# A change to a kernel

A Trainium2 kernel in Tile. Each change is traced through the code before it is run; then its result is given, and at the end why.

## The inputs

From the reference program:

~~~python
D_MODEL = 2048
BATCH = 1
SEQ = 256
DEPTH = 2
CHUNK = 64
N_MEM = 256
N_BRANCH = 4
BRANCH_WIDTH = D_MODEL // 4
HEAD_DIM = 128
N_HEADS = BRANCH_WIDTH // HEAD_DIM
IDX_HEADS = 8
IDX_DIM = 64
TOPK_MAX = 256
Q_BLOCK = 128
ROPE_BASE = 10000.0
EPS = 1e-6
W = BRANCH_WIDTH
SPLIT_SIZES = (W, W, W, W, IDX_HEADS * IDX_DIM, IDX_DIM, IDX_HEADS,
               W, W, W, W,
               W, W, W, W,
               W, W,
               N_BRANCH * D_MODEL)
IN_WIDTH = sum(SPLIT_SIZES)
kernel_name = 'hybrid_dsa_retnet_hgrn2_gated_block'
_drawn_inputs = setup_inputs
def setup_inputs(seed: int = 0) -> dict:
    key = jax.random.key(seed)
    ks = jax.random.split(key, 12)
    x = jax.random.normal(ks[0], (BATCH, SEQ, D_MODEL), jnp.float32)
    mem = jax.random.normal(ks[1], (BATCH, N_MEM, D_MODEL), jnp.float32)
    norm_g = 1.0 + 0.02 * jax.random.normal(ks[2], (DEPTH, D_MODEL), jnp.float32)
    w_in = jax.random.normal(ks[3], (DEPTH, D_MODEL, IN_WIDTH), jnp.float32) * D_MODEL ** -0.5
    qk_norm_g = 1.0 + 0.02 * jax.random.normal(ks[4], (DEPTH, 4, HEAD_DIM), jnp.float32)
    ret_norm_g = 1.0 + 0.02 * jax.random.normal(ks[5], (DEPTH, N_HEADS, HEAD_DIM), jnp.float32)
    hgrn_norm_g = 1.0 + 0.02 * jax.random.normal(ks[6], (DEPTH, N_HEADS, HEAD_DIM), jnp.float32)
    lb_logits = 0.5 * jax.random.normal(ks[7], (DEPTH, N_HEADS, HEAD_DIM), jnp.float32)
    w_mem_kv = jax.random.normal(ks[8], (DEPTH, D_MODEL, 2 * W), jnp.float32) * D_MODEL ** -0.5
    w_branch = jax.random.normal(ks[9], (DEPTH, N_BRANCH, W, D_MODEL), jnp.float32) * W ** -0.5
    w_out = jax.random.normal(ks[10], (DEPTH, D_MODEL, D_MODEL), jnp.float32) * D_MODEL ** -0.5
    return {'x': x, 'mem': mem, 'norm_g': norm_g, 'w_in': w_in, 'qk_norm_g': qk_norm_g,
            'ret_norm_g': ret_norm_g, 'hgrn_norm_g': hgrn_norm_g, 'lb_logits': lb_logits,
            'w_mem_kv': w_mem_kv, 'w_branch': w_branch, 'w_out': w_out}
def setup_inputs(seed=0):
    import zlib
    import numpy as np
    out = dict(_drawn_inputs(seed))
    spreads = {}
    factors = {'qk_norm_g': 8.0, 'ret_norm_g': 5.241, 'hgrn_norm_g': 5.611}
    for name, (base, spread) in spreads.items():
        noise = np.random.default_rng([zlib.crc32(name.encode()), seed]).standard_normal(out[name].shape)
        drawn = base * np.exp(spread * noise) if base else spread * noise
        out[name] = jnp.asarray(drawn.astype(out[name].dtype))
    for name, factor in factors.items():
        out[name] = (out[name] * factor).astype(out[name].dtype)
    return out
~~~

## The kernel

This version passes the check below. Parts that the changes do not touch are left out, as marked.

~~~python
from collections import deque
from contextlib import ExitStack
import numpy as np
import concourse.bass as bass
import concourse.tile as tile
from concourse import mybir
from concourse._compat import with_exitstack
F32 = mybir.dt.float32
F32R = mybir.dt.float32r
U8 = mybir.dt.uint8
AF = mybir.ActivationFunctionType
OP = mybir.AluOpType
AX = mybir.AxisListType
DM, S, L, W, NH, HD, CH = 2048, 256, 2, 512, 4, 128, 64
NIH, NID, TOPK = 8, 64, 64
EPS = 1e-6
ISQ = HD ** -0.5
NEG, TAKEN, BETWEEN = -3.0e38, -3.3e38, -3.1e38
O_AQ, O_AK, O_AV, O_AZ, O_QI, O_KI = 0, 512, 1024, 1536, 2048, 2560
O_BQ, O_BK, O_BV, O_BZ = 2632, 3144, 3656, 4168
O_CF, O_CI, O_CQ, O_CZ = 4680, 5192, 5704, 6216
O_MQ, O_MZ, O_G = 6728, 7240, 7752
INW = O_G + 4 * DM
BR_ORDER = (2, 0, 3, 1)
CHUNKS = (
    [(O_CF, 512), (O_CQ, 512), (O_CI, 512), (O_CZ, 512)]
    + [(O_QI, 256), (O_QI + 256, 328), (O_AQ, 512), (O_AK, 512), (O_AV, 512), (O_AZ, 512)]
    + [(O_MQ, 512), (O_MZ, 512), (O_BQ, 512), (O_BK, 512), (O_BV, 512), (O_BZ, 512)]
    + [(O_G + n * DM + d * 512, 512) for d in range(4) for n in BR_ORDER]
)
CHUNK_AT, _o = {}, 0
for _c, _n in CHUNKS:
    CHUNK_AT[_c] = _o
    _o += DM * _n
assert _o == DM * INW
C_ID, C_D, C_COS, C_SIN, C_LEV = 0, 32, 32 + 1536, 32 + 1536 + 256, 32 + 1536 + 512
QUADS, FROM = (2, 8), (0, 1, 2, 0, 1, 0)
C_END = C_LEV + 16 + 48 * len(QUADS)
def shape_constants():
    c = np.zeros((128, C_END), np.float32)
    s = np.arange(128) % 32
    c[:, C_ID:C_ID + 32] = s[:, None] == np.arange(32)[None, :]
    log_g = np.log1p(-np.exp2(-5.0 - np.arange(NH)))
    t = np.arange(S)
    dist = np.abs(t[None, :] - t[:, None])
    seen = (t[:, None] // CH) <= (t[None, :] // CH)
    dec = np.where(seen[:, None, :], np.exp(log_g[None, :, None] * dist[:, None, :]), 0.0) * ISQ
    c[:, C_D:C_D + 1024] = dec[:128].reshape(128, 1024)
    c[:, C_D + 1024:C_D + 1536] = dec[128:, :, 128:].reshape(128, 512)
    inv = np.float32(10000.0) ** (-np.arange(0, HD, 2, dtype=np.float32) / np.float32(HD))
    ang = t.astype(np.float32)[:, None] * inv[None, :]
    cos, sin = np.cos(ang), np.sin(ang)
    for i in range(2):
        r = slice(128 * i, 128 * i + 128)
        c[:, C_COS + 128 * i:C_COS + 128 * i + 128] = np.concatenate([cos[r], cos[r]], 1)
        c[:, C_SIN + 128 * i:C_SIN + 128 * i + 128] = np.concatenate([-sin[r], sin[r]], 1)
    c[:, C_LEV:C_LEV + 16] = s[:, None] == 2 * np.arange(16)[None, :]
    for i, m in enumerate(QUADS):
        at, block = np.divmod(np.arange(48), 6 * m)
        start = 4 * m * at + m * np.array(FROM)[block // m]
        c[:, C_LEV + 16 + 48 * i:C_LEV + 64 + 48 * i] = (s[:, None] >= start) & (s[:, None] < start + m)
    return c
class Task:
    def __init__(self, steps):
        self.steps, self.done, self.value, self.ready = steps, False, None, 0.0
    def step(self, account=None):
        if account:
            account.touched = 0.0
        try:
            moved = next(self.steps) is not BLOCKED
        except StopIteration as e:
            self.done, self.value, moved = True, e.value, True
        if account and moved:
            self.ready = account.touched + MARGIN
        return moved
class Account:
    def __init__(self):
        self.at, self.touched, self.table = dict(te=0.0, ve=0.0, ac=0.0, po=0.0), 0.0, None
    def add(self, engine, cost, behind=()):
        start = max([self.at["te"]] + [self.at[e] for e in behind] + [self.at[engine]])
        self.at[engine] = start + cost
        self.touched = max(self.touched, self.at[engine])
    def late(self):
        return max(self.at["ve"], self.at["ac"]) - self.at["te"]
class Counted:
    def __init__(self, engine, name, account):
        self.engine, self.name, self.account = engine, name, account
    def cost(self, op, args, kw):
        n = max([int(np.prod(a.shape[1:])) for a in (*args, *kw.values()) if isinstance(a, bass.AP)] + [8])
        if self.name == "po":
            return 600 if op == "dma_start" else 1700 + n
        if self.name == "ve":
            return 155 + (1.4 if op == "copy_predicated" else 1.05) * n
        func, table = kw.get("func", args[2] if op == "activation" and len(args) > 2 else None), 0
        if func in (AF.Exp, AF.Sigmoid) and func != self.account.table:
            self.account.table, table = func, 1300
        return 215 + 0.8 * n + table + (200 if kw.get("accum_out") is not None else 0)
    def __getattr__(self, op):
        call = getattr(self.engine, op)
        def counted(*args, **kw):
            self.account.add(self.name, self.cost(op, args, kw))
            return call(*args, **kw)
        return counted
class Array:
    def __init__(self, engine, account):
        self.engine, self.account = engine, account
    def matmul(self, out, w, x, **kw):
        n, k, m = int(np.prod(x.shape[1:])), w.shape[0], w.shape[1]
        if x.dtype == F32R:
            cost = (n + 32) / 2.4
        else:
            cost = (4 * n + 10) / 2.4 * (1.2 if k * m < 128 * 128 else 1.0) * k / 128 * m / 128
        self.account.at["te"] += cost
        self.account.touched = max(self.account.touched, self.account.at["te"])
        return self.engine.matmul(out, w, x, **kw)
BLOCKED = object()
MEM_ORDER = ((0, 0, 0), (1, 0, 0), (0, 0, 1), (1, 0, 1)) + tuple(
    (i, b, j) for b in range(4) for i in range(2 * L) if b or i > 1 for j in range(2))
PAIR_ORDER = ((0, 0), (0, 1), (0, 2), (1, 0), (1, 1), (1, 2), (0, 3), (1, 3))
HALVES = (slice(0, 256), slice(256, 512))
GEN, HL, RAW = 18, 4, 4
MOVES, STEPS, BANKS, WARM = 4, 2, 2, 7
MARGIN, LATE = 500.0, 2500.0
class Stream:
    def __init__(self, account):
        self.account = account
        self.loaded = self.cut = self.used = self.ticks = self.idle = self.banks = 0
        self.owed = self.due = self.sent = 0
        self.raw, self.parts, self.tasks, self.moves = deque(), deque(), [], deque()
    def add(self, steps):
        t = Task(steps)
        self.tasks.append(t)
        return t
    def rest(self, n):
        until = self.ticks + n
        while self.ticks < until:
            yield BLOCKED
    def bank(self):
        while self.banks == BANKS:
            yield BLOCKED
        self.banks += 1
    def free(self):
        self.banks -= 1
    def tick(self, part=1.0):
        self.ticks += part
        self.owed = min(self.owed + MOVES * part, MOVES)
        while self.owed >= 1 and self.moves:
            self.owed -= 1
            self.sent += 1
            self.moves.popleft()(self.sent)
    def pump(self, part):
        self.tick(part)
        self.due = min(self.due + STEPS * part, STEPS)
        for t in list(self.tasks):
            if self.due < 1 or self.account.late() > LATE:
                break
            if self.account.at["te"] >= t.ready:
                self.due -= t.step(self.account)
            if t.done:
                self.tasks.remove(t)
# ... lines 161 to 173 left out
def gemm_plan(wmem, win, wbr, wout):
    p = []
    def add(src, off, n, nb=4):
        p.extend((src, off + b * 512 * n, n) for b in range(nb))
    p.extend((wmem, i * DM * 512 + b * 512 * 512, 512) for b in range(4) for i in range(2 * L))
    def pair(*at):
        p.extend((src, off + b * 512 * 512, 512) for (src, off), b in ((at[i], b) for i, b in PAIR_ORDER))
# ... lines 181 to 191 left out
    return p
def wait_for(box, key):
    while key not in box:
        yield BLOCKED
    return box[key]
@with_exitstack
def trunk(ctx: ExitStack, tc: tile.TileContext, x, xt, memt, ng, qkg, hg, lbl, win, wmem, wbr, wout,
# ... lines 199 to 201 left out
    te, sy = Array(nc.tensor, account), nc.sync
    ve, ac, po = (Counted(e, n, account) for e, n in ((nc.vector, "ve"), (nc.scalar, "ac"), (nc.gpsimd, "po")))
    cst = ctx.enter_context(tc.tile_pool(name="cst", bufs=1))
    wpool = ctx.enter_context(tc.tile_pool(name="wpool", bufs=HL))
    gen = ctx.enter_context(tc.tile_pool(name="gen", bufs=GEN))
    xtp = ctx.enter_context(tc.tile_pool(name="xtp", bufs=8))
    sml = ctx.enter_context(tc.tile_pool(name="sml", bufs=24))
    psg = ctx.enter_context(tc.tile_pool(name="psg", bufs=2, space=bass.MemoryType.PSUM))
    psb = ctx.enter_context(tc.tile_pool(name="psb", bufs=2, space=bass.MemoryType.PSUM))
    def G(shape, name, dt=F32):
        return gen.tile(shape, dt, tag="g", name=name)
    def SM(n, name):
        return sml.tile([128, n], F32, tag="s", name=name)
    def PB(name):
        return psb.tile([128, 1024], F32, tag="pb", name=name)
    def dram(t, off, pitch, n):
        return bass.AP(tensor=t.tensor, offset=t.offset + off, ap=[[pitch, 128], [1, n]])
    xs = cst.tile([128, 2, DM], F32, name="xs")
    csb = cst.tile([128, C_END], F32, name="csb")
    msb = cst.tile([128, C_END - C_LEV], U8, name="msb")
    ones = cst.tile([128, 32], F32, name="ones")
    ngs = cst.tile([128, L, 16], F32, name="ngs")
    qks = cst.tile([128, L, 4], F32, name="qks")
    hgs = cst.tile([128, 2, W], F32, name="hgs")
    lbs = cst.tile([128, L, NH], F32, name="lbs")
    nhalf = cst.tile([128, 1], F32, name="nhalf")
# ... lines 228 to 231 left out
    stream = Stream(account)
    def load(pieces=((0, 4),)):
        src, off, n = plan[stream.loaded]
        raw = wpool.tile([128, 4, n], F32, tag="raw", name="raw", bufs=RAW)
        stream.loaded += 1
        stream.raw.append((raw, n))
        def part(a, b, u=slice(0, n)):
            if u.stop - u.start < n:
                sy.dma_start(raw[:, a, u], dram(src, off + a * n + u.start, 4 * n, u.stop - u.start))
            else:
                sy.dma_start(raw[:, a:b, :].rearrange("p k n -> p (k n)"), dram(src, off + a * n, 4 * n, (b - a) * n))
# ... lines 243 to 245 left out
    def half(n):
        hi = wpool.tile([128, 2, n], F32R, tag="hi", name="whi")
        lo = wpool.tile([128, 2, n], F32R, tag="lo", name="wlo")
        stream.parts.append((hi, lo))
        stream.cut += 1
        return hi, lo
    def cut_piece(hi, lo, r):
        ac.copy(hi, r)
        account.at["ve"] = max(account.at["ve"], account.at["ac"])
        ve.tensor_sub(lo, r, hi.bitcast(F32))
    def split_weights():
        raw, n = stream.raw[0]
        j = stream.cut % 2
        hi, lo = half(n)
        cut_piece(hi, lo, raw[:, 2 * j:2 * j + 2, :])
        if j:
            next_load()
    def next_load():
        stream.raw.popleft()
        if stream.loaded < len(plan):
            load()
    def gemms(lhs, outs, n, names, tail=False, order=None, then=None):
        tiles = [psg.tile([128, 2, 512], F32, tag="pg", name=name) for name in names[:2]]
# ... lines 269 to 298 left out
        return rows if tail else tiles
    def gemm(lhs, src, off, n, name, tail=False):
        return gemms(lhs, [(src, off)], n, [name], tail)[0]
    def split(src, pool, tag, name):
        hi = pool.tile([128, 4, 256], F32R, tag=tag, name=name + "h")
        lo = pool.tile([128, 4, 256], F32R, tag=tag, name=name + "l")
        ac.copy(hi, src)
        ve.tensor_sub(lo, src, hi.bitcast(F32))
        return hi, lo
    def split_scaled(src, g, pool, tag, name):
        hi = pool.tile([128, 4, 256], F32R, tag=tag, name=name + "h")
        lo = pool.tile([128, 4, 256], F32R, tag=tag, name=name + "l")
        for k in range(4):
            ac.activation(hi[:, k, :], src[:, k, :], AF.Copy, scale=g[:, k:k + 1])
            ve.scalar_tensor_tensor(lo[:, k, :], src[:, k, :], g[:, k:k + 1], hi.bitcast(F32)[:, k, :],
                                    op0=OP.mult, op1=OP.subtract)
        return hi, lo
    def mean(ss, n, scale, name):
        v = SM(n, name + "v")
        ve.tensor_scalar(v, ss, scale, EPS, op0=OP.mult, op1=OP.add)
        return v
    def root(v, n, name):
        r = SM(n, name + "r")
        po.tensor_tensor(r, v, nhalf.to_broadcast([128, n]), op=OP.pow)
        return r
    def rsq(ss, n, scale, name):
        v = mean(ss, n, scale, name)
        yield from stream.rest(1)
        return root(v, n, name)
    def fold(cuts, nb, name):
        inner = G([128, nb, 128], name + "i")
        at = 0
        for shape, src in cuts:
            n = int(np.prod(shape))
            part = inner[:, at:at + n, :]
            if len(shape) == 2:
                part = part.rearrange("p (a b) c -> p a b c", a=shape[0])
            ve.transpose(part, src)
            at += n
        yield from stream.rest(1)
        whole = G([128, nb, 128], name)
        def move(q, a, b):
            q.dma_start(whole[b, :, a], inner[a, :, b])
        cut = [slice(32 * i, 32 * i + 32) for i in range(4)]
        left = [(a, b) for a in cut for b in cut]
        def moved(i):
            move((po, sy)[i % 2], *left.pop())
        stream.moves.extend([moved] * 16)
        while left:
            yield BLOCKED
        yield from stream.rest(3)
        return whole
    def transposed(src, name):
        u = yield from fold([((4, 2), src.rearrange("p t (h c) -> p h t c", h=4))], 8, name)
        return u.rearrange("p (h t) c -> p h (t c)", h=4)
    def evac(ps, rs, name, n=512):
        u = G([128, 2, n], name)
        for t in range(2):
            if rs is None:
                ac.copy(u[:, t, :], ps[:, t, :n])
            else:
                ac.activation(u[:, t, :], ps[:, t, :n], AF.Copy, scale=rs[:, t:t + 1])
        return u
    def bc(a, n):
        return a[:, :, None].to_broadcast([128, a.shape[1], n])
    def normed_t(ps, rs, g, name):
        u = evac(ps, rs, name + "u")
        def turn():
            sq = G([128, 2, 512], name + "sq")
            ac.activation(sq, u, AF.Square)
            yield
            ss = SM(8, name + "ss")
            ve.reduce_sum(ss, sq.rearrange("p t (h d) -> p (t h) d", h=4), axis=AX.X)
            r = yield from rsq(ss, 8, 1.0 / HD, name)
            yield
            qn = u.rearrange("p t (h d) -> p (t h) d", h=4)
            ve.tensor_mul(qn, qn, bc(r, HD))
            yield
            pt = yield from transposed(u, name + "pt")
            ac.activation(pt, pt, AF.Copy, scale=g)
            return pt
        return turn()
    def gate_path(ps, rs, name):
        sg = G([128, 2, 512], name + "sg")
        zs = G([128, 2, 512], name + "zs")
        for t in range(2):
            ac.activation(sg[:, t, :], ps[:, t, :], AF.Sigmoid, scale=rs[:, t:t + 1])
            ve.scalar_tensor_tensor(zs[:, t, :], ps[:, t, :], rs[:, t:t + 1], sg[:, t, :],
                                    op0=OP.mult, op1=OP.mult)
        return zs
    def branch_t(y, name):
        u = yield from transposed(y, name + "pt")
        return split(u, gen, "g", name)
    def head_norm(ps, zs, g, name):
        v = ps.rearrange("p (a d) -> p a d", a=8)
        zg = G([128, 2, 512], name + "zg")
        ve.tensor_tensor(zg, zs, g[:, None, :].to_broadcast([128, 2, W]), op=OP.mult)
        sq = G([128, 8, 128], name + "sq")
        ac.activation(sq, v, AF.Square)
        yield
        ss = SM(8, name + "ss")
        ve.reduce_sum(ss, sq, axis=AX.X)
        r = yield from rsq(ss, 8, 1.0 / HD, name)
        yield
        y1 = G([128, 8, 128], name + "y1")
        ve.tensor_mul(y1, v, bc(r, HD))
        stream.free()
        y = G([128, 2, 512], name + "y")
        ve.tensor_tensor(y, y1.rearrange("p (t h) d -> p t (h d)", t=2), zg, op=OP.mult)
        yield
        return (yield from branch_t(y, name))
    def attend(box, names, keys, name):
        qt = yield from wait_for(box, names[0])
        kt = yield from wait_for(box, names[1])
        masks = None
        if names[4] is not None:
            masks = yield from wait_for(box, names[4])
        y = G([128, 2, 512], name + "y")
        for t in range(2):
            nk = keys[t]
            nb = nk // 128
            yield from stream.bank()
            lg = PB(f"{name}lg{t}")[:, :4 * nk].rearrange("p (h s) -> p h s", h=4)
            for h in range(4):
                te.matmul(lg[:, h, :], qt[:, h, t * 128:t * 128 + 128], kt[:, h, :nk], start=True, stop=True)
            yield
            if masks is not None:
                lm = G([128, 4, nk], f"{name}lm{t}")
                ve.tensor_add(lm, lg, masks[t][:, None, :].to_broadcast([128, 4, nk]))
                lg = lm
                stream.free()
            mx = SM(4, f"{name}mx{t}")
            ve.reduce_max(mx, lg, axis=AX.X)
            nm = SM(4, f"{name}nm{t}")
            ve.tensor_scalar(nm, mx, -ISQ, None, op0=OP.mult)
            yield
            p = G([128, 4, nk], f"{name}p{t}")
            sm = SM(4, f"{name}sm{t}")
            for h in range(4):
                ac.activation(p[:, h, :], lg[:, h, :], AF.Exp, bias=nm[:, h:h + 1], scale=ISQ,
                              accum_out=sm[:, h:h + 1])
                if h == 1:
                    yield
            if masks is None:
                stream.free()
            yield
            rc = SM(4, f"{name}rc{t}")
            ve.reciprocal(rc, sm)
            pt = yield from fold([((4 * nb,), p.rearrange("p h (b s) -> p (h b) s", b=nb))], 4 * nb, f"{name}pT{t}")
            pt = pt.rearrange("p (h b) s -> p h (b s)", h=4)
            v = yield from wait_for(box, names[2])
            yield
            yield from stream.bank()
            ov = PB(f"{name}ov{t}")[:, :512].rearrange("p (h d) -> p h d", h=4)
            for h in range(4):
                for b in range(nb):
                    te.matmul(ov[:, h, :], pt[:, h, b * 128:b * 128 + 128], v[:, b, h * 128:h * 128 + 128],
                              start=b == 0, stop=b == nb - 1)
            yield
            on = G([128, 4, 128], f"{name}on{t}")
            ve.tensor_mul(on, ov, bc(rc, HD))
            stream.free()
            zs = yield from wait_for(box, names[3])
            ve.tensor_tensor(y[:, t, :], on.rearrange("p h d -> p (h d)"), zs[:, t, :], op=OP.mult)
            yield
        yield
        return (yield from branch_t(y, name))
    def selection(qi0, qi1, name):
        wv = SM(16, name + "w").rearrange("p (t h) -> p t h", t=2)
        ve.tensor_scalar(wv, qi1[:, :, 320:328], NIH ** -0.5, None, op0=OP.mult)
        kk = G([128, 2, 2, 64], name + "kk")
        ac.copy(kk, qi1[:, :, None, 256:320].to_broadcast([128, 2, 2, 64]))
        yield
        kit = yield from fold([((2,), kk.rearrange("p t a d -> p t (a d)"))], 2, name + "kt")
        kit = kit.rearrange("p t s -> p (t s)")
        qit = yield from fold([((2, 2), u[:, :, :256].rearrange("p t (b c) -> p b t c", b=2)) for u in (qi0, qi1)],
                              8, name + "qt")
        qit = qit.rearrange("p (b t) s -> p b (t s)", b=4)
        masks = []
        for t in range(2):
            nk = 128 * (t + 1)
            per = 1024 // nk
            sc = G([128, nk], f"{name}sc{t}")
            for g in range(8 // per):
                yield
                yield from stream.bank()
                ps = PB(f"{name}rp{t}{g}").rearrange("p (h s) -> p h s", h=per)
                for h in range(g * per, g * per + per):
                    j = (h % 2) * (per // 2) + (h % per) // 2
                    q = slice((h % 2) * 64, (h % 2) * 64 + 64)
                    te.matmul(ps[:, j, :], qit[q, h // 2, t * 128:t * 128 + 128], kit[q, :nk],
                              start=True, stop=True)
                rl = G([128, per, nk], f"{name}rl{t}{g}")
                ac.activation(rl, ps, AF.Relu, scale=NID ** -0.5)
                stream.free()
                for h in range(g * per, g * per + per):
                    j = (h % 2) * (per // 2) + (h % per) // 2
                    if h == 0:
                        ve.tensor_scalar(sc, rl[:, j, :], wv[:, t, h:h + 1], None, op0=OP.mult)
                    else:
                        ve.scalar_tensor_tensor(sc, rl[:, j, :], wv[:, t, h:h + 1], sc, op0=OP.mult, op1=OP.add)
            ve.memset(sc[0:64, nk - 64:nk], NEG)
            m8 = [SM(8, f"{name}m8{t}{i}") for i in range(2)]
            for i in range(TOPK // 8):
                yield
                ve.max(m8[i % 2], sc)
                ve.match_replace(sc, m8[i % 2], sc, TAKEN)
            mk = G([128, nk], f"{name}mk{t}")
            ve.tensor_scalar(mk, sc, BETWEEN, -1.0e30, op0=OP.is_gt, op1=OP.mult)
            masks.append(mk)
        return masks
    def rope_t(ps, rs, name):
        a = G([128, 2, 512], name + "a")
        b = G([128, 2, 512], name + "b")
        def rotate(t):
            pv = ps[:, t, :].rearrange("p (h d) -> p h d", h=4)
            av = a[:, t, :].rearrange("p (h d) -> p h d", h=4)
            bv = b[:, t, :].rearrange("p (h d) -> p h d", h=4)
            ct = csb[:, C_COS + 128 * t:C_COS + 128 * t + 128][:, None, :].to_broadcast([128, 4, 128])
            st = csb[:, C_SIN + 128 * t:C_SIN + 128 * t + 128][:, None, :].to_broadcast([128, 4, 128])
            ve.scalar_tensor_tensor(av, pv, rs[:, t:t + 1], ct, op0=OP.mult, op1=OP.mult)
            for lo, hi in ((0, 64), (64, 0)):
                ve.scalar_tensor_tensor(bv[:, :, lo:lo + 64], pv[:, :, hi:hi + 64], rs[:, t:t + 1],
                                        st[:, :, lo:lo + 64], op0=OP.mult, op1=OP.mult)
        rotate(0)
        def turn():
            rotate(1)
            yield
            ve.tensor_tensor(a, a, b, op=OP.add)
            yield
            return (yield from transposed(a, name + "pt"))
        return turn()
    def mix_values(blocks, v, name):
        ps = PB(name + "o").rearrange("p (t h d) -> p t h d", t=2, h=4)
        a00, a01, a11 = blocks
        for h in range(4):
            d = slice(h * 128, h * 128 + 128)
            te.matmul(ps[:, 0, h, :], a00(h), v[:, 0, d], start=True, stop=True)
        for h in range(4):
            d = slice(h * 128, h * 128 + 128)
            te.matmul(ps[:, 1, h, :], a01(h), v[:, 0, d], start=True, stop=False)
            te.matmul(ps[:, 1, h, :], a11(h), v[:, 1, d], start=False, stop=True)
        return ps.rearrange("p t h d -> p (t h d)")
    def retention_scores(qt, kt, name):
        yield from stream.bank()
        p0 = PB(name + "s0").rearrange("p (h t) -> p h t", h=4)
        for h in range(4):
            te.matmul(p0[:, h, :], kt[:, h, 0:128], qt[:, h, :], start=True, stop=True)
        s0 = G([128, 4, 256], name + "s0s")
        ve.tensor_mul(s0, p0, csb[:, C_D:C_D + 1024].rearrange("p (h t) -> p h t", h=4))
        stream.free()
        yield
        yield from stream.bank()
        p1 = PB(name + "s1")[:, :512].rearrange("p (h t) -> p h t", h=4)
        for h in range(4):
            te.matmul(p1[:, h, :], kt[:, h, 128:256], qt[:, h, 128:256], start=True, stop=True)
        s1 = G([128, 4, 128], name + "s1s")
        ve.tensor_mul(s1, p1, csb[:, C_D + 1024:C_D + 1536].rearrange("p (h t) -> p h t", h=4))
        stream.free()
        return (lambda h: s0[:, h, 0:128]), (lambda h: s0[:, h, 128:256]), (lambda h: s1[:, h, :])
    def hgrn_scores(uf, uq, lb, olb, name):
        f = yield from transposed(uf, name + "f")
        ac.activation(f, f, AF.Sigmoid)
        for h in range(4):
            ve.tensor_scalar(f[:, h, :], f[:, h, :], olb[:, h:h + 1], lb[:, h:h + 1], op0=OP.mult, op1=OP.add)
        yield
        kd = G([128, 4, 256], name + "k")
        ve.tensor_scalar(kd, f, -1.0, 1.0, op0=OP.mult, op1=OP.add)
        q0 = yield from transposed(uq, name + "q0")
        qd = G([128, 4, 256], name + "q")
        ve.tensor_mul(qd, q0, f)
        yield
        kf, qf = (u.rearrange("p h t -> p (h t)") for u in (kd, qd))
        tot = f.rearrange("p h t -> p (h t)")
        def decayed(m, tot):
            nb = 512 // m
            tv = tot.rearrange("p (b two) -> p b two", two=2)
            qv = qf.rearrange("p (b two j) -> p b two j", two=2, j=m)
            kv = kf.rearrange("p (b two j) -> p b two j", two=2, j=m)
            ve.tensor_mul(qv[:, :, 1, :], qv[:, :, 1, :], tv[:, :, 0:1].to_broadcast([128, nb, m]))
            ve.tensor_mul(kv[:, :, 0, :], kv[:, :, 0, :], tv[:, :, 1:2].to_broadcast([128, nb, m]))
            if m == 64:
                return None
            nt = G([128, nb], f"{name}T{m}")
            ve.tensor_mul(nt, tv[:, :, 0], tv[:, :, 1])
            return nt
        strips = [slice(32 * i, 32 * i + 32) for i in range(4)]
        def eight(mask, *shape):
            return mask[:, None].to_broadcast([128, 8, *shape])
        own = G([128, 1024], name + "own")
        ve.tensor_mul(own, q0.rearrange("p h t -> p (h t)"), kf)
        yield
        near = G([128, 512], name + "near")
        ve.tensor_mul(near, qf.rearrange("p (b two) -> p b two", two=2)[:, :, 1],
                      kf.rearrange("p (b two) -> p b two", two=2)[:, :, 0])
        a = G([128, 8, 128], name + "A")
        po.memset(a, 0.0)
        yield from stream.rest(2)
        yield from stream.bank()
        ps = PB(name + "dg")
        for i, st in enumerate(strips):
            te.matmul(ps[st, 0:256].rearrange("p (g t) -> p g t", g=8), ones,
                      own.rearrange("p (g i t) -> p g i t", g=8, i=4)[:, :, i, :], start=True, stop=True)
        for i, st in enumerate(strips):
            te.matmul(ps[st, 512:640].rearrange("p (g t) -> p g t", g=8), ones,
                      near.rearrange("p (g i t) -> p g i t", g=8, i=4)[:, :, i, :], start=True, stop=True)
        in32 = G([128, 8, 32], name + "in")
        ve.tensor_mul(in32, ps[:, 0:256].rearrange("p (g t) -> p g t", g=8), eight(ident, 32))
# ... lines 607 to 610 left out
        tot = decayed(1, tot)
        for i, m in enumerate(QUADS):
            n = 8 // m
            yield
# ... lines 615 to 628 left out
            for g in range(8):
                for i, st in enumerate(strips):
                    te.matmul(ps[st, g, :], kd[:, g // 2, (g % 2) * 128 + 32 * i:(g % 2) * 128 + 32 * i + 32],
                              vs[g // 4][:, g % 4, 48 * i:48 * i + 48], start=True, stop=True)
            pv = ps.rearrange("p g (n x) -> p g n x", n=n)
            av = in32.rearrange("p g (n x) -> p g n x", n=n)
            for t0, at, w in ((1, 0, 3), (2, 3, 2), (3, 5, 1)):
                ve.copy_predicated(av[:, :, :, t0 * m:], eight(mask[:, :, at * m:(at + w) * m], n, w * m),
                                   pv[:, :, :, at * m:(at + w) * m])
            stream.free()
# ... lines 639 to 642 left out
        yield
        for st in strips:
            ve.tensor_copy(a[st, :, st], in32[st])
        vs = []
        for half in range(2):
            qv = qf[:, 512 * half:512 * half + 512].rearrange("p (n b j) -> p n b j", b=4, j=32)
            dv = tot.rearrange("p (h n b) -> p h n b", h=2, b=4)[:, half]
            vt = G([128, 4, 6, 32], f"{name}V{half}")
            ac.copy(vt[:, :, 0:4:3, :], qv[:, :, 1:3, :])
            ac.copy(vt[:, :, 5, :], qv[:, :, 3, :])
            ve.tensor_mul(vt[:, :, 1:5:3, :], qv[:, :, 2:4, :], dv[:, :, 1:3, None].to_broadcast([128, 4, 2, 32]))
            ve.tensor_mul(vt[:, :, 2, :], vt[:, :, 4, :], dv[:, :, 1:2].to_broadcast([128, 4, 32]))
            vs.append(vt.rearrange("p g b j -> p g (b j)"))
        yield from stream.rest(2)
        yield from stream.bank()
        ps = PB(name + "l2").rearrange("p (g t) -> p g t", g=8)
        for g in range(8):
            for i, (c, w) in enumerate(((0, 96), (96, 64), (160, 32))):
                te.matmul(ps[strips[i], g, 128 - w:], kd[:, g // 2, (g % 2) * 128 + 32 * i:(g % 2) * 128 + 32 * i + 32],
                          vs[g // 4][:, g % 4, c:c + w], start=True, stop=True)
        for i, w in enumerate((96, 64, 32)):
            ac.copy(a[strips[i], :, 128 - w:], ps[strips[i], :, 128 - w:])
        stream.free()
        yield
        tot = decayed(32, tot)
        yield
        decayed(64, tot)
        yield from stream.rest(3)
        yield from stream.bank()
        ps = PB(name + "x")[:, :512].rearrange("p (h t) -> p h t", h=4)
        for h in range(4):
            te.matmul(ps[:, h, :], kd[:, h, 0:128], qd[:, h, 128:256], start=True, stop=True)
        ax = G([128, 4, 128], name + "AX")
        ac.copy(ax, ps)
        stream.free()
        return (lambda h: a[:, 2 * h, :]), (lambda h: ax[:, h, :]), (lambda h: a[:, 2 * h + 1, :])
    def split_later(raw, after, name):
        yield from stream.rest(after)
        return split(raw, gen, "g", name)
    warm = G([128, 128], "warm")
    ve.memset(warm, 0.0)
    heat = PB("heat")
    for i in range(WARM):
        te.matmul(heat[:, :128], warm, warm, start=True, stop=True)
    memr = [G([128, 4, 256], "memr") for b in range(4)]
    def mem_part(a, b):
        sy.dma_start(memr[0][:, a:b, :], memt[:, a:b, :])
    ac.dma_start(memr[0][:, 0:1, :], memt[:, 0:1, :])
    wa, wb = load(()), load(())
    wa(0, 1, HALVES[0])
# ... lines 693 to 704 left out
    hi = G([128, 4, 256], "memh", F32R)
    lo = G([128, 4, 256], "meml", F32R)
    ra, rb = (raw for raw, n in list(stream.raw)[:2])
    def first_block(k, on):
        on(hi[:, k, :], memr[0][:, k, :])
        ve.tensor_sub(lo[:, k, :], memr[0][:, k, :], hi[:, k, :].bitcast(F32))
# ... lines 711 to 728 left out
    def next_block(b):
        yield from stream.rest(8 * b - 10)
        sy.dma_start(memr[b], memt[:, 4 * b:4 * b + 4, :])
# ... lines 732 to 734 left out
    box = {}
    def keep(key, steps):
        box[key] = yield from steps
    def first_constants():
        yield from stream.rest(1)
        sy.dma_start(ngs, ng)
        sy.dma_start(csb[:, :C_D], cf[:, :C_D])
        yield from stream.rest(2)
        sy.dma_start(qks, qkg)
        sy.dma_start(lbs, lbl)
    def first_turned(b):
        yield from stream.rest(3 + 4 * b)
        raw = G([128, 4, 256], "xr")
        sy.dma_start(raw, xt[:, 4 * b:4 * b + 4, :])
        yield from stream.rest(7)
        return split_scaled(raw, ngs[:, 0, 4 * b:4 * b + 4], xtp, "xt", f"x0{b}")
    ssq0 = SM(8, "ssq0")
    def first_squares(c):
        yield from stream.rest(19 + 2 * c)
        sy.dma_start(xs[:, :, c * 512:c * 512 + 512], x[:, :, c * 512:c * 512 + 512])
        yield from stream.rest(7)
        for t in range(2):
            sq = G([128, 512], "xsq")
            ac.activation(sq, xs[:, t, c * 512:c * 512 + 512], AF.Square,
                          accum_out=ssq0[:, t * 4 + c:t * 4 + c + 1])
    def last_constants():
        yield from stream.rest(27)
        sy.dma_start(csb[:, C_D:], cf[:, C_D:])
        yield from stream.rest(7)
        po.tensor_copy(msb, csb[:, C_LEV:C_END])
        lower_bounds()
    lbv = cst.tile([128, L, NH], F32, name="lbv")
    olb = cst.tile([128, L, NH], F32, name="olb")
# ... lines 768 to 781 left out
    def rms(ssq, l):
        s2 = SM(2, f"ss{l}")
        ve.reduce_sum(s2, ssq.rearrange("p (t c) -> p t c", t=2), axis=AX.X)
        return root(mean(s2, 2, 1.0 / DM, f"rs{l}"), 2, f"rs{l}")
    def scale_of(ssq, ready, l):
        while not all(t.done for t in ready):
            yield BLOCKED
        return rms(ssq, l)
    stream.add(first_constants())
# ... lines 791 to 793 left out
    def keys_of(l):
        def take(ps):
            stream.add(keep(f"mk{l}", normed_t(ps, None, qks[:, l, 3:4], f"mk{l}")))
        return take
    def values_of(l):
        def take(ps):
            box[f"mv{l}"] = evac(ps, None, f"mv{l}")
        return take
    stream.banks = BANKS
    gemms(memx, [(wmem, i * DM * 512) for i in range(2 * L)], 512, [f"m{a}{l}" for l in range(L) for a in "kv"],
          order=MEM_ORDER, then=[f(l) for l in range(L) for f in (keys_of, values_of)])
    stream.banks = 0
    for l in range(L):
        sy.dma_start(hgs.rearrange("p a b -> p (a b)"), hg[l].partition_broadcast(128))
        def proj(c0, n=512, name="u"):
            return gemm(xh, win, l * DM * INW + CHUNK_AT[c0], n, name)
        def key(n, l=l):
            return f"{n}{l}"
        def mixed(scores, v, z, g, name):
            sc = yield from wait_for(box, key(scores))
            vt = yield from wait_for(box, key(v))
            zs = yield from wait_for(box, key(z))
            yield
            yield from stream.bank()
            return (yield from head_norm(mix_values(sc, vt, name), zs, g, name + "n"))
        def retain():
            q = yield from wait_for(box, key("bq"))
            k = yield from wait_for(box, key("bk"))
            return (yield from retention_scores(q, k, "b"))
        br = {}
        early = []
        def scaled(name, l=l):
            def take(ps):
                if isinstance(early[0], Task):
                    early[0] = stream.finish(early[0])
                early.append(evac(ps, early[0], name))
            return take
        early.append(rs)
        gemms(xh, [(win, l * DM * INW + CHUNK_AT[c]) for c in (O_CF, O_CQ)], 512, ["u", "u"], order=[(i, b, j) for i, b in PAIR_ORDER for j in range(2)],
              then=[scaled("uf"), scaled("uq")])
        rs, uf, uq = early
        stream.add(keep(key("cs"), hgrn_scores(uf, uq, lbv[:, l, :], olb[:, l, :], "c")))
        br[2] = stream.add(mixed("cs", "ci", "cz", hgs[:, 1, :], "c"))
        box[key("ci")] = evac(proj(O_CI), rs, "ci")
        box[key("cz")] = gate_path(proj(O_CZ), rs, "cz")
        qi0 = evac(proj(O_QI, 256), rs, "qi0", 256)
        qi1 = evac(proj(O_QI + 256, 328), rs, "qi1", 328)
        stream.add(keep(key("ix"), selection(qi0, qi1, "ix")))
        stream.add(keep(key("aq"), normed_t(proj(O_AQ), rs, qks[:, l, 0:1], "aq")))
        stream.add(keep(key("ak"), normed_t(proj(O_AK), rs, qks[:, l, 1:2], "ak")))
        br[0] = stream.add(attend(box, [key(n) for n in ("aq", "ak", "av", "az", "ix")], (128, 256), "a"))
        box[key("av")] = evac(proj(O_AV), rs, "av")
        box[key("az")] = gate_path(proj(O_AZ), rs, "az")
        stream.add(keep(key("mq"), normed_t(proj(O_MQ), rs, qks[:, l, 2:3], "mq")))
        br[3] = stream.add(attend(box, [key("mq"), f"mk{l}", f"mv{l}", key("mz"), None], (256, 256), "m"))
        box[key("mz")] = gate_path(proj(O_MZ), rs, "mz")
        stream.add(keep(key("bq"), rope_t(proj(O_BQ), rs, "bq")))
        stream.add(keep(key("bk"), rope_t(proj(O_BK), rs, "bk")))
        stream.add(keep(key("bs"), retain()))
        br[1] = stream.add(mixed("bs", "bv", "bz", hgs[:, 0, :], "b"))
        box[key("bv")] = evac(proj(O_BV), rs, "bv")
        box[key("bz")] = gate_path(proj(O_BZ), rs, "bz")
        def merged(acc, d):
            u = yield from transposed(acc, "mgp")
            return split(u, gen, "g", f"mg{d}")
        mg = []
        for d in range(4):
            acc = G([128, 2, 512], f"acc{d}")
            for i, n in enumerate(BR_ORDER):
                pg = proj(O_G + n * DM + d * 512)
                gt = G([128, 2, 512], "gate")
                for t in range(2):
                    ac.activation(gt[:, t, :], pg[:, t, :], AF.Sigmoid, scale=rs[:, t:t + 1])
                if isinstance(br[n], Task):
                    br[n] = stream.finish(br[n])
                pb = gemm([br[n]], wbr, ((l * 4 + n) * 4 + d) * W * 512, 512, "bw")
                if i == 0:
                    ve.tensor_mul(acc, pb, gt)
                else:
                    ve.tensor_mul(gt, pb, gt)
                    ve.tensor_tensor(acc, acc, gt, op=OP.add)
            mg.append(stream.add(merged(acc, d)))
        def turned(c, xc, nssq, l=l):
            u = yield from transposed(xc, "xp")
            r = split_scaled(u, ngs[:, l + 1, 4 * c:4 * c + 4], xtp, "xt", f"x1{c}")
            for t in range(2):
                sq = G([128, 512], "xsq")
                ac.activation(sq, xc[:, t, :], AF.Square, accum_out=nssq[:, t * 4 + c:t * 4 + c + 1])
            return r
        if l + 1 < L:
            nssq = SM(8, "ssq1")
        nx = []
        def added(c, l=l):
            def take(ps):
                for t in range(2):
                    xc = xs[:, t, c * 512:c * 512 + 512]
                    ve.tensor_add(xc, ps[t] if isinstance(ps, list) else ps[:, t, :], xc)
                    if l == L - 1:
                        sy.dma_start(out[:, t, c * 512:c * 512 + 512], xc)
                if l + 1 < L:
                    nx.append(stream.add(turned(c, xs[:, :, c * 512:c * 512 + 512], nssq)))
            return take
# ... lines 896 to 901 left out
def _cols(w, chunks):
    parts = [w[:, c:c + n].reshape(-1, 4, 128, n).transpose(0, 2, 1, 3).reshape(-1) for c, n in chunks]
    return np.concatenate(parts)
# ... lines 905 to 923 left out
def kernel(**inputs):
# ... lines 925 to 928 left out
    for name, v in _layout(inputs).items():
        arrays[f"in_{name}"] = v
        args.append(nc.dram_tensor(f"in_{name}", v.shape, mybir.dt.from_np(v.dtype), kind="ExternalInput").ap())
    args.append(nc.dram_tensor("out_0", (128, 2, DM), F32, kind="ExternalOutput").ap())
# ... lines 933 to 939 left out
~~~

## The check

Each version is built for the chip and then run in the instruction-level simulator with its race detector on. The run must end, and the outputs must be finite and agree with the reference within bounds. A version can fail by a data race, a semaphore race, a deadlock, NaN or inf, wrong values, a read of memory that it has not written, or a refusal by the build. The simulator fills memory that was never written with NaN and refuses most reads of bytes that still belong to an earlier tile. Tile gives a tile its slot at its first write; tiles of one tag take their slots in the order in which the code first writes them, while other ready work may be reordered; a deadlock over slots is found when the kernel is built.

## Change 1, to the kernel above

~~~diff
--- before.py
+++ after.py
@@ -34,6 +34,7 @@
     _o += DM * _n
 assert _o == DM * INW
 C_ID, C_D, C_COS, C_SIN, C_LEV = 0, 32, 32 + 1536, 32 + 1536 + 256, 32 + 1536 + 512
+LAST = ((0, 0, 0, 32, 64), (1, 1, 96, 64, 64), (2, 2, 160, 96, 32), (3, 0, 64, 96, 32))
 QUADS, FROM = (2, 8), (0, 1, 2, 0, 1, 0)
 C_END = C_LEV + 16 + 48 * len(QUADS)
 def shape_constants():
@@ -361,6 +362,16 @@
         return u
     def bc(a, n):
         return a[:, :, None].to_broadcast([128, a.shape[1], n])
+    def halved(src, name):
+        n = src.shape[2]
+        hi, lo = G([128, 4, n], name + "hi", F32R), G([128, 4, n], name + "lo", F32R)
+        ac.copy(hi, src)
+        yield
+        ve.tensor_sub(lo, src, hi.bitcast(F32))
+        return hi, lo
+    def triple(out, w, x):
+        for i, (a, b) in enumerate(((0, 0), (0, 1), (1, 0))):
+            te.matmul(out, w[a], x[b], start=i == 0, stop=i == 2)
     def normed_t(ps, rs, g, name):
         u = evac(ps, rs, name + "u")
         def turn():
@@ -414,13 +425,22 @@
         if names[4] is not None:
             masks = yield from wait_for(box, names[4])
         y = G([128, 2, 512], name + "y")
+        ks = None
         for t in range(2):
             nk = keys[t]
             nb = nk // 128
+            if nk == 256:
+                qs = yield from halved(qt[:, :, t * 128:t * 128 + 128], f"{name}q{t}")
+                if ks is None:
+                    ks = yield from halved(kt, name + "k")
+                yield from stream.rest(2)
             yield from stream.bank()
             lg = PB(f"{name}lg{t}")[:, :4 * nk].rearrange("p (h s) -> p h s", h=4)
             for h in range(4):
-                te.matmul(lg[:, h, :], qt[:, h, t * 128:t * 128 + 128], kt[:, h, :nk], start=True, stop=True)
+                if nk == 256:
+                    triple(lg[:, h, :], [u[:, h, :] for u in qs], [u[:, h, :] for u in ks])
+                else:
+                    te.matmul(lg[:, h, :], qt[:, h, t * 128:t * 128 + 128], kt[:, h, :nk], start=True, stop=True)
             yield
             if masks is not None:
                 lm = G([128, 4, nk], f"{name}lm{t}")
@@ -463,6 +483,7 @@
             yield
         yield
         return (yield from branch_t(y, name))
+    strips = [slice(32 * i, 32 * i + 32) for i in range(4)]
     def selection(qi0, qi1, name):
         wv = SM(16, name + "w").rearrange("p (t h) -> p t h", t=2)
         ve.tensor_scalar(wv, qi1[:, :, 320:328], NIH ** -0.5, None, op0=OP.mult)
@@ -483,11 +504,13 @@
                 yield
                 yield from stream.bank()
                 ps = PB(f"{name}rp{t}{g}").rearrange("p (h s) -> p h s", h=per)
-                for h in range(g * per, g * per + per):
-                    j = (h % 2) * (per // 2) + (h % per) // 2
-                    q = slice((h % 2) * 64, (h % 2) * 64 + 64)
-                    te.matmul(ps[:, j, :], qit[q, h // 2, t * 128:t * 128 + 128], kit[q, :nk],
-                              start=True, stop=True)
+                for h in range(g * per, g * per + per, 2):
+                    for st in strips:
+                        for odd in range(2):
+                            q = slice(odd * 64, odd * 64 + 64)
+                            te.matmul(ps[st, odd * (per // 2) + (h % per) // 2, :],
+                                      qit[q, h // 2, t * 128 + st.start:t * 128 + st.stop], kit[q, :nk],
+                                      start=True, stop=True)
                 rl = G([128, per, nk], f"{name}rl{t}{g}")
                 ac.activation(rl, ps, AF.Relu, scale=NID ** -0.5)
                 stream.free()
@@ -540,10 +563,13 @@
             te.matmul(ps[:, 1, h, :], a11(h), v[:, 1, d], start=False, stop=True)
         return ps.rearrange("p t h d -> p (t h d)")
     def retention_scores(qt, kt, name):
+        ks = yield from halved(kt[:, :, 0:128], name + "k")
+        qs = yield from halved(qt, name + "q")
+        yield from stream.rest(2)
         yield from stream.bank()
         p0 = PB(name + "s0").rearrange("p (h t) -> p h t", h=4)
         for h in range(4):
-            te.matmul(p0[:, h, :], kt[:, h, 0:128], qt[:, h, :], start=True, stop=True)
+            triple(p0[:, h, :], [u[:, h, :] for u in ks], [u[:, h, :] for u in qs])
         s0 = G([128, 4, 256], name + "s0s")
         ve.tensor_mul(s0, p0, csb[:, C_D:C_D + 1024].rearrange("p (h t) -> p h t", h=4))
         stream.free()
@@ -582,7 +608,6 @@
             nt = G([128, nb], f"{name}T{m}")
             ve.tensor_mul(nt, tv[:, :, 0], tv[:, :, 1])
             return nt
-        strips = [slice(32 * i, 32 * i + 32) for i in range(4)]
         def eight(mask, *shape):
             return mask[:, None].to_broadcast([128, 8, *shape])
         own = G([128, 1024], name + "own")
@@ -657,11 +682,11 @@
         yield from stream.bank()
         ps = PB(name + "l2").rearrange("p (g t) -> p g t", g=8)
         for g in range(8):
-            for i, (c, w) in enumerate(((0, 96), (96, 64), (160, 32))):
-                te.matmul(ps[strips[i], g, 128 - w:], kd[:, g // 2, (g % 2) * 128 + 32 * i:(g % 2) * 128 + 32 * i + 32],
+            for to, i, c, t0, w in LAST:
+                te.matmul(ps[strips[to], g, t0:t0 + w], kd[:, g // 2, (g % 2) * 128 + 32 * i:(g % 2) * 128 + 32 * i + 32],
                           vs[g // 4][:, g % 4, c:c + w], start=True, stop=True)
-        for i, w in enumerate((96, 64, 32)):
-            ac.copy(a[strips[i], :, 128 - w:], ps[strips[i], :, 128 - w:])
+        for to, i, c, t0, w in LAST:
+            ac.copy(a[strips[i], :, t0:t0 + w], ps[strips[to], :, t0:t0 + w])
         stream.free()
         yield
         tot = decayed(32, tot)
~~~

### Trace

1. Hunks, in order.
- `LAST`: four tuples (to, i, c, t0, w).
- `halved`: two F32R tiles `hi`, `lo` of tag "g" (18 slots); `triple`: three accumulating matmuls into one `out`.
- `attend`: for `nk == 256`, `qs`, `ks` from `halved`, and `triple` into `lg` (tag "pb", [128,1024] fp32, 2 banks).
- `strips` moves out of `hgrn_scores` to the level of `trunk`.
- `selection`: each matmul splits into four 32-partition strips, with `odd` innermost.
- `retention_scores`: `ks`, `qs` halved, `triple` into `p0`.
- `hgrn_scores` "l2": four matmuls per g, four `ac.copy` from `ps[strips[to]]` to `a[strips[i]]`.

2. `halved`. `ac.copy(hi, src)` writes `hi` before `ve.tensor_sub(lo, src, hi.bitcast(F32))` reads it, and Tile orders the pair. Both DVE inputs start at partition 0, so the quadrant hang cannot arise. Largest tile: [128,4,256]×4 B = 4096 B, equal to `G([128, 2, 512])`, so the slot size of "g" holds. The slice `qt[:, :, t*128:t*128+128]` is [128,4,128] and `n` = 128 matches.

3. `triple` and the written bits. Do four groups in two banks clear each other? `lg[:, h, :]` with nk=256 is 256 fp32 = 1 KiB: h=0,1 in bank 0, h=2,3 in bank 1. For h=0, i=0 has `start=True` and clears bank 0's bits, and i=1,2 add. Then h=1's start clears the bits again, but h=0's group is complete and its data stay. The Trainium skill, "PSUM — Partial Sum Buffer", states that the first matmul clears bits and not data. Groups run in sequence, so no open group is cut. Each output stays inside one bank.

4. `triple` values and operands. Terms: hi·hi + hi·lo + lo·hi, with lo·lo dropped, which is second order in the rounding error. In `attend`, w is `qs` [128 d, 128 tokens] and x is `ks` [128, 256], the roles of the old `qt`, `kt`. In retention, w is `ks` [128,128] and x is `qs` [128,256], as in the old `kt[:, h, 0:128], qt[:, h, :]`. Both operands are F32R, written as F32R by ACT and DVE, with 128 output partitions from partition 0. The F32R matmul call in `gemms` is left out.

5. `ks` caching. For "a", keys (128,256): t=0 takes the plain matmul, t=1 builds `qs` and `ks` from the full `kt` [128,4,256]. For "m", keys (256,256): `ks` is built at t=0 and reused at t=1, and only `qs` is rebuilt, from tokens 128..255. Every `ks` read follows its write through `if ks is None`.

6. Slots of "g". New live tiles: "a" holds 4 more until the t=1 logits. "m" holds 4 at t=0, then 2 (`ks`) across the whole t=0 pass until the t=1 logits. Retention holds 4 until `p0`. Does the peak pass 18?
- Long-lived tiles before the change include `mk0, mv0, mk1, mv1` from the first `gemms`, `br[2]` (2 tiles), later `br[0]` (2), and `av, az, mq, mz`, masks 2, `y` per attend.
- Around "m" t=0 in layer 0: mk0, mv0, mk1, mv1 (4), br2 (2), mq, mz, y (3), `ks` 2, `p` plus `inner` and `whole` (3) give 14. `rope_t`'s `a`, `b` or a running "a" attend (aq, ak, av, az, mask, y) come on top.
- How far these overlap depends on pacing in `gemms` and `finish`, which are left out.
The total cannot be formed, so a slot deadlock at build stays possible but is not shown.

7. `strips`. It is assigned in `trunk` before `selection` or `hgrn_scores` runs. The loops in `hgrn_scores` bind `st` and `i`, never `strips`, in the printed lines. Lines 607 to 628 are partly left out. The name resolves.

8. `selection` indices. For t=0, per=8, g=0: h=0,2,4,6, j = odd·4 + h//2. The old j for head h+odd was odd·4 + ((h+odd)%8)//2, which is the same, and `h // 2` is also unchanged. For t=1, per=4, g=1: h=4 gives j=0,2 and h=6 gives j=1,3. The old values for heads 4,5,6,7 were 0,2,1,3. The unchanged readers `rl[:, j, :]` still match. The weight `qit[q, h//2, t*128+st.start : t*128+st.stop]` is [64,32], writing `ps[st]`. Four strips cover 128 partitions and all j, so the Relu reads nothing unwritten.

9. `selection` banks. Two row tiles (q=0:64, 64:128) alternate on every matmul. The same PSUM page warns that writes from different row tiles into one bank × quadrant collide. For t=0, columns j·128: odd=0 gives j 0..3, bank 0, and odd=1 gives j 4..7, bank 1. For t=1, columns j·256: j 0,1 in bank 0 and j 2,3 in bank 1. Each row tile keeps its own bank through `odd * (per // 2)`. Column tiles start at 0, 32, 64, 96, which are allowed positions. Every matmul is start and stop, so the bits do not matter.

10. "l2" values. `vt` blocks: 0=q1, 1=q2·d1, 2=q3·d2·d1, 3=q2, 4=q3·d2, 5=q3. The old strip 0 took c 0:96 into columns 32:128. Now tuple 1 takes c 0:64 into 32:96, and tuple 4 takes c 64:96 (block 2) with `kd` strip i=0 into `ps[strips[3], g, 96:128]`. Tuple 2 is c 96:160 into 64:128 and tuple 3 is c 160:192 into 96:128, both the old ones. `ps` is [128,8,128]: g=0..3 in bank 0, g=4..7 in bank 1, and t0+w ≤ 128. All use K=128 and one row tile, with four column tiles in four quadrants.

11. "l2" copies. Each read region equals a written region. The fourth is `ac.copy(a[strips[0], :, 96:128], ps[strips[3], :, 96:128])`: input at partition 96, output at partition 0, 32 partitions each. Can ScalarE shift partitions? The Trainium skill, "SBUF — State Buffer", says each operand is one start address with a single channel count per instruction, so different start partitions are encodable, and both are quadrant starts. Whether the builder accepts this form for ScalarE, the Trainium skill does not say. The writes to `a` cover strip 0 over 32:96 and 96:128, strip 1 over 64:128, strip 2 over 96:128. That is the old cover, disjoint from the diagonal `a[st, :, st]`. The neighbouring copies write disjoint parts of `a`, and `stream.free()` still follows them.

12. Bank accounting. `halved` and `rest(2)` precede `stream.bank()`, so no "pb" slot is held during the new waits, and the `free()` calls are unchanged.

13. Weighing. No printed line gives a certain fault. The possible ones, by order met: a slot deadlock on "g" at build (step 6), then a refusal of the partition-shifted copy (step 11). The riskiest memory access in the changed code is the alternation of row tiles into `ps` in `selection`, closed by `odd * (per // 2)`, which sends them to different banks. The forecast is a pass, with deadlock over "g" as the main alternative.

Verdict before the run: it passes the check (chance of passing: 62 in 100).

### Result

The version deadlocked.

~~~text
DeadlockException: Deadlock detected!
Tile raw_3363 (needed by I-3364, InstDMACopy from kernel.py::243) is waiting for a slot of tag 'raw' (without tag= or offset=, a tile's tag is its name) of pool 'wpool' (bufs=4); all of that tag's slots are held by raw_3184, raw_3226, raw_3268, raw_3319.
Tile bqb_3322 (needed by I-3324, InstTensorScalarPtr from kernel.py::103) is waiting for a slot of tag 'g' of pool 'gen' (bufs=18); all of that tag's slots are held by akpt_2614, apT0_3179, aqpt_2485, av_2543, azzs_2735, bqa_3321, cnh_2757, cnl_2758, ixmk1_3034, mk0pt_841, mk1pt_995, mkhi_3312, mq0hi_3288, mq0lo_3289, mqpt_3125, mv0_729, mv1_819, mzzs_3133.
Tile whi_3415 (needed by I-3417, InstTensorCopy from kernel.py::103) is waiting for a slot of tag 'hi' of pool 'wpool' (bufs=4); all of that tag's slots are held by whi_3315, whi_3340, whi_3359, whi_3390.
If the tiles on a line above must be live at the same time, raise bufs= for their tag or give some of them another tag.
  line 958, in kernel: with tile.TileContext(nc, schedule_with_timeline_sim=True) as tc:
~~~

## Trying a fix

Step 6 left open whether "g" overflows; the message settles it. Its second line lists 18 holders for bufs=18. Fifteen are `mk0pt`, `mk1pt`, `mv0`, `mv1`, `cnh`, `cnl`, `aqpt`, `akpt`, `av`, `azzs`, `ixmk1`, `apT0`, `mqpt`, `mzzs`, `bqa`; the other three, `mq0hi`, `mq0lo`, `mkhi`, come from `halved`. `halved` yields after `ac.copy(hi, src)`, so `rope_t` writes `bqa` and then needs a slot for `bqb`. The three halves are released only by logits matmuls that stand later in the code. The raw and whi lines likely follow from the stalled queues. A repair must keep halves out of "g" and write none whose use lies beyond a yield. Two more "g" slots would cover only `bqb` and the missing low half, while `retention_scores` asks for four, so it needs the same repair.

~~~diff
--- before.py
+++ after.py
@@ -363,14 +363,16 @@
     def bc(a, n):
         return a[:, :, None].to_broadcast([128, a.shape[1], n])
-    def halved(src, name):
+    def halved(src):
         n = src.shape[2]
-        hi, lo = G([128, 4, n], name + "hi", F32R), G([128, 4, n], name + "lo", F32R)
+        hi, lo = (gen.tile([128, 2, n], F32R, tag=f"h{n}", name=f"h{n}{u}", bufs=2) for u in "hl")
         ac.copy(hi, src)
-        yield
         ve.tensor_sub(lo, src, hi.bitcast(F32))
         return hi, lo
     def triple(out, w, x):
-        for i, (a, b) in enumerate(((0, 0), (0, 1), (1, 0))):
-            te.matmul(out, w[a], x[b], start=i == 0, stop=i == 2)
+        for at in (0, 2):
+            wp, xp = halved(w[:, at:at + 2, :]), halved(x[:, at:at + 2, :])
+            for h in range(2):
+                for i, (a, b) in enumerate(((0, 0), (0, 1), (1, 0))):
+                    te.matmul(out[:, at + h, :], wp[a][:, h, :], xp[b][:, h, :], start=i == 0, stop=i == 2)
     def normed_t(ps, rs, g, name):
         u = evac(ps, rs, name + "u")
@@ -426,19 +428,13 @@
             masks = yield from wait_for(box, names[4])
         y = G([128, 2, 512], name + "y")
-        ks = None
         for t in range(2):
             nk = keys[t]
             nb = nk // 128
-            if nk == 256:
-                qs = yield from halved(qt[:, :, t * 128:t * 128 + 128], f"{name}q{t}")
-                if ks is None:
-                    ks = yield from halved(kt, name + "k")
-                yield from stream.rest(2)
             yield from stream.bank()
             lg = PB(f"{name}lg{t}")[:, :4 * nk].rearrange("p (h s) -> p h s", h=4)
-            for h in range(4):
-                if nk == 256:
-                    triple(lg[:, h, :], [u[:, h, :] for u in qs], [u[:, h, :] for u in ks])
-                else:
+            if nk == 256:
+                triple(lg, qt[:, :, t * 128:t * 128 + 128], kt)
+            else:
+                for h in range(4):
                     te.matmul(lg[:, h, :], qt[:, h, t * 128:t * 128 + 128], kt[:, h, :nk], start=True, stop=True)
             yield
@@ -564,11 +560,7 @@
         return ps.rearrange("p t h d -> p (t h d)")
     def retention_scores(qt, kt, name):
-        ks = yield from halved(kt[:, :, 0:128], name + "k")
-        qs = yield from halved(qt, name + "q")
-        yield from stream.rest(2)
         yield from stream.bank()
         p0 = PB(name + "s0").rearrange("p (h t) -> p h t", h=4)
-        for h in range(4):
-            triple(p0[:, h, :], [u[:, h, :] for u in ks], [u[:, h, :] for u in qs])
+        triple(p0, kt[:, :, 0:128], qt)
         s0 = G([128, 4, 256], name + "s0s")
         ve.tensor_mul(s0, p0, csb[:, C_D:C_D + 1024].rearrange("p (h t) -> p h t", h=4))
~~~

Halves now live in tags h128 and h256, two slots each, for two heads at a time. Each pair's last matmul is emitted before the next pair is written, with no yield between, so no holder waits on later code. "g" serves the passing kernel's tiles again. New space is 2 × 1 KiB plus 2 × 2 KiB, about 6 KiB, and likely fits. Added copy costs shift the task order, so another "g" overflow, or the untested partition-shifted copy, remains the main risk. Chance of passing: 66 in 100.

The patched version passed the check.

The run confirms that the patch, which moves the halves out of "g" and also drops the yields between their writes and their matmuls, removes the deadlock for the check, and that the shifted copies pass; it was not run on a chip. "A repair must keep halves out of "g" and write none whose use lies beyond a yield" asks too much: enough slots for "g" would also do where SBUF has room, and halves with enough slots of their own may cross a yield. Whether two more "g" slots would have been enough was not run; `retention_scores` asks for its four later, when the halves of "m" may already be free. Given up are the reuse of `ks` across both "m" passes and the overlap that `halved`'s yield and `rest(2)` allowed. No hunk was tested alone.

## Why change 1 failed

The deciding rule comes from the message: tiles of one tag that are live together cannot outnumber `bufs`, and a tile keeps its slot until its last use. The wait of `bqb` cannot end through the halves: the low half of `ks` is first written after `bqb` in the order of tag "g", and the matmuls that would free `mq0hi`, `mq0lo` and `mkhi` cannot finish without that low half; the last uses of the other holders likely stand later in the code too. Before the change the logits and score matmuls read `qt` and `kt` directly, so no extra "g" tile stood between a yield and its matmul. The shortage is real for this schedule; the patch removes it rather than silencing a check.

On a chip. The build stops while the instructions are being ordered, so no program exists and nothing reaches a chip.

The trace in hindsight. Step 6 asked "Does the peak pass 18?", counted 14, and stopped at "The total cannot be formed". Step 13 then ranked that open question below a pass.

The count placed the peak after the "m" logits, where `qs` is already released. It named the running "a" attend and `a`, `b` without adding them.

The printed order allows a sum before the logits. `br[3]` is added right before `proj(O_MZ)` and `rope_t(proj(O_BQ), ...)`, and `rotate(0)` writes `a` and `b` at once. The tiles are mk0, mv0, mk1, mv1 (4), cnh, cnl (2), mq, mz (2), `qs` and `ks` (4), and `a`, `b` (2), which give 14. An unfinished "a" attend adds aq, ak, av, az and a mask, giving 19, before any tile of its `fold`. Whether that attend is still unfinished there depends on the left-out pacing; the holders `apT0` and `ixmk1` in the message show that it was.

Step 6 also counted `y` as live, but `y` gets its slot at its first write, at the end of the t=0 pass. It counted `p`, `inner` and `whole` as live together too, but the `ve.transpose` that is the last reader of `p` must finish before the moves first write `whole`, so `p` and `whole` need not be held at once. The partition-shifted copy of step 11 is unchanged in the patched version, which passed the check.

To carry over. When a change adds tiles to a shared pool tag with fixed `bufs`, add up every tile of that tag that concurrent tasks can hold at each later first write of the tag, above all while the new tiles wait for their last partner. A sum above `bufs` makes that write wait; it is a deadlock when no holder's last use can run before the write. If a plausible overlap meets both conditions, forecast the slot deadlock instead of leaving the sum open.
